# A change to a kernel

A Trainium2 kernel in raw Bass. Each change is traced through the code before it is run; then its result is given, and at the end why.

## The inputs

From the reference program:

~~~python
D_MODEL = 1024
BATCH = 1
SEQ = 256
DEPTH = 2
N_A = DEPTH // 2
N_B = DEPTH - N_A
N_DENSE = (DEPTH + 1) // 2
N_MOE = DEPTH // 2
N_MEM = 256
M_HEADS = 4
M_HEAD_DIM = 64
M_W = M_HEADS * M_HEAD_DIM
A_HEADS = 4
A_QK_DIM = 96
A_V_DIM = 192
A_CHUNK = 64
A_QK_W = A_HEADS * A_QK_DIM
A_V_W = A_HEADS * A_V_DIM
A_IN = 2 * A_QK_W + 2 * A_V_W + 2 * A_HEADS + M_W
MIX_A = A_V_W + M_W
B_HEADS = 6
Q_LORA = 384
KV_LORA = 256
QK_NOPE = 128
QK_ROPE = 64
V_HEAD = 128
B_QK_HEAD = QK_NOPE + QK_ROPE
B_IN = Q_LORA + M_W
MIX_B = B_HEADS * V_HEAD + M_W
ROPE_THETA = 10000.0
Q_BLOCK = 128
D_FF = 3584
N_EXPERTS = 8
TOP_K = 2
EPS = 1e-6
kernel_name = "yoco_mlstm_mla_memory_moe_block"
~~~

The reference program's inputs, by name, type and shape:

~~~text
x: float32 [1, 256, 1024]
mem: float32 [1, 256, 1024]
positions: int32 [1, 256]
a_norm: float32 [1, 1024]
a_w_in: float32 [1, 1024, 2568]
a_gate_bias: float32 [1, 8]
a_head_norm: float32 [1, 768]
a_w_out: float32 [1, 1024, 1024]
b_norm: float32 [1, 1024]
b_w_in: float32 [1, 1024, 640]
b_q_a_norm: float32 [1, 384]
b_w_uq: float32 [1, 384, 1152]
b_q_head_norm: float32 [1, 192]
b_w_out: float32 [1, 1024, 1024]
kv_norm: float32 [1024]
w_dkv: float32 [1024, 320]
kv_a_norm: float32 [256]
w_ukv: float32 [256, 1536]
k_head_norm: float32 [192]
mem_norm: float32 [2, 1024]
mem_w_kv: float32 [2, 1024, 512]
mem_q_norm: float32 [2, 64]
mem_k_norm: float32 [2, 64]
ffn_norm: float32 [2, 1024]
dense_w_gate_up: float32 [1, 1024, 7168]
dense_w_down: float32 [1, 3584, 1024]
moe_router: float32 [1, 1024, 8]
moe_w_gate_up: float32 [1, 8, 1024, 7168]
moe_w_down: float32 [1, 8, 3584, 1024]
~~~

## The kernel

This version passes the check below. Parts that the changes do not touch are left out, as marked.

~~~python
from contextlib import ExitStack
import numpy as np
import concourse.bass as bass
from concourse import mybir
ALU = mybir.AluOpType
ACT = mybir.ActivationFunctionType
AX = mybir.AxisListType
F32 = mybir.dt.float32
FR = mybir.dt.float32r
I32 = mybir.dt.int32
U32 = mybir.dt.uint32
P = 128
# ... lines 13 to 16 left out
CAP = 128
NEG = -float(2.0 ** 100)
ROPE_THETA = 10000.0
def build(nc, T, out):
    SEQ, D = T["x"].shape[1:]
    NT = SEQ // P
    KD = D // P
# ... lines 24 to 32 left out
    QKH = T["b_q_head_norm"].shape[1]
    BH = T["b_w_uq"].shape[2] // QKH
# ... lines 35 to 38 left out
    NE = T["moe_router"].shape[2]
# ... lines 40 to 53 left out
    KH = KD // 2
# ... lines 55 to 115 left out
    with ExitStack() as ctx:
# ... lines 117 to 119 left out
        def S(name):
            if name not in sems:
                sems[name] = ctx.enter_context(nc.semaphore(name))
            return sems[name]
        PS = ctx.enter_context(nc.psum_tensor("PS", [P, 8, 512], F32))
# ... lines 125 to 131 left out
        xres = sb("xres", [P, NT, D])
        with nc.sbuf_tensor("gatr", [P, 8, SEQ], FR) as gatr:
            pass
        xn = sb("xn", [P, NT, D])
# ... lines 136 to 140 left out
        ones = sb("ones", [P, P])
# ... lines 142 to 148 left out
        before = sb("before", [P, P])
# ... lines 150 to 159 left out
        rx = sb("rx", [P, NT])
# ... lines 161 to 242 left out
        Sx = carve(o, NT, CAP); o += NT * CAP
# ... lines 244 to 247 left out
        iota = carve(o, CAP); o += CAP
        iotai = arena[:, o:o + CAP].bitcast(I32); o += CAP
        m8 = carve(o, NT, 8); o += NT * 8
        idxf = carve(o, NT, 8); o += NT * 8
        idx8 = arena[:, o:o + NT * 8].bitcast(U32).rearrange("p (a b) -> p a b", a=NT); o += NT * 8
        oh1 = carve(o, NT, NE); o += NT * NE
        oh2 = carve(o, NT, NE); o += NT * NE
        picked = carve(o, NT + 1, NE); o += (NT + 1) * NE
        first_slot = carve(o, CAP); o += CAP
        key = carve(o, NT); o += NT
        ranks = carve(o, NT, NE); o += NT * NE
# ... lines 259 to 281 left out
        NORMS = ["x0", "mem", "mq0", "mk0", "hm", "mk1", "x1", "x2", "ckv", "cq", "mq1", "kh", "qh0", "qh1", "qh2", "x3a", "x3b"]
        nidx = {n: i for i, n in enumerate(NORMS)}
# ... lines 284 to 294 left out
        SUMMED = {"x1": (1, 3), "x2": (4, 6), "x3a": (7,), "x3b": (9,)}
        KEPT = {"x0": rx, "mem": rm, "x1": rx, "x2": rx, "ckv": rkv, "cq": rcq, "x3a": rx[:, 0:1], "x3b": rx[:, 1:2]}
        OWN_SUMS = ("mem", "x0", "x1", "x2", "ckv", "cq", "x3a", "x3b")
# ... lines 298 to 301 left out
        def sums(name):
            return sumsq[:, nidx[name] % 2, :]
# ... lines 304 to 325 left out
        def bcast(ap, n):
            return bass.AP(ap.tensor, ap.offset, [list(d) for d in ap.ap] + [[0, n]])
        gcol = {}
        at = 0
        for name, n in (("a_norm", KD), ("b_norm", KD), ("kv_norm", KD), ("mem0", KD), ("mem1", KD), ("ffn0", KD),
                        ("ffn1", KD), ("head", avw // P), ("q_a", QL // P), ("kv_a", KVL // P),
# ... lines 332 to 360 left out
        def front_cut(n):
# ... lines 362 to 370 left out
            k0, g = w // nk, gcol[of[part]] + int(half) * KH
            return [(src[:, k * k0:(k + 1) * k0], hi[:, k * k0:(k + 1) * k0], lo[:, k * k0:(k + 1) * k0], gains[:, g + k:g + k + 1])
                    for k in range(nk)]
        def over(ap, n):
            dims = [list(d) for d in ap.ap]
            return bass.AP(ap.tensor, ap.offset, dims[:1] + [[0, n]] + dims[1:])
# ... lines 377 to 390 left out
        def _(sp):
            def fill_big(h, view):
                k, n = view.shape[1:]
                sp.dma_start(ring[:, h * SLOT:h * SLOT + k * n].rearrange("p (k n) -> p k n", k=k), view).then_inc(S(f"slot_full{h}"), 16)
            def fill_ffn(h, gu, dn, n):
                for view, k, ks, ns in ffn_parts(gu, dn, n):
                    dst = ring[:, h * SLOT:(h + 1) * SLOT].rearrange("p (k n) -> p k n", k=k)
                    sp.dma_start(dst[:, ks, ns], view).then_inc(S(f"slot_full{h}"), 16)
            for t in range(NT):
                sp.dma_start(xres[:, t], x_d[t * P:(t + 1) * P]).then_inc(S(f"x_in{t}"), 16)
            for part in range(2):
                w0, view = FIRST[part], stream[0][1][:, 2 * part:2 * part + 2, :]
                sp.dma_start(ring[:, w0].rearrange("p (k n) -> p k n", k=2), view).then_inc(S("first_in" if part == 0 else f"slot_full{place[0]}"), 16)
            sp.wait_ge(S("x_in0"), 16)
# ... lines 405 to 407 left out
            sp.dma_start(bias_i[:, :], gb[0:AH]).then_inc(S("bias_in"), 16)
            sp.dma_start(bias_f[:, :], gb[AH:2 * AH]).then_inc(S("bias_in"), 16)
            for t in range(NT):
                sp.dma_start(memS[:, t], mem_d[t * P:(t + 1) * P]).then_inc(S(f"mem_in{t}"), 16)
            for n in (3, 4, 5):
                fill_big(place[n], stream[n][1])
            sp.dma_start(posi[:, :], T["positions"][0].rearrange("(t p) -> p t", p=P),
                         allow_slow_non_contiguous=True).then_inc(S("pos_in"), 16)
            sp.dma_start(router[:, :, :], rows(T["moe_router"][0])).then_inc(S("router_in"), 16)
            for w, v in enumerate((T["k_head_norm"], T["b_q_head_norm"][0])):
                sp.dma_start(hg[:, w * QKH:(w + 1) * QKH], bass.AP(v.tensor, v.offset, [[0, P]] + [list(d) for d in v.ap])).then_inc(S("hg_in"), 16)
            for n, (name, view) in enumerate(stream):
                if n < SLOTS:
                    continue
                sp.wait_ge(S("lows"), n - SLOTS + 1)
# ... lines 423 to 426 left out
            def fill_expert(h, gu, dn, b, q):
                dst = ring[:, h * SLOT:(h + 1) * SLOT].rearrange("p (k n) -> p k n", k=2)
                for view, ks, ns in expert_parts(gu, dn, b, q):
                    sp.dma_start(dst[:, ks, ns], view).then_inc(S(f"slot_full{h}"), 16)
            def load_expert(i, gu, dn, dn_before):
                for b in range(NBE):
                    if is_first(i) and b == 5:
                        sp.wait_ge(S("table_in"), 32 + 32 * NT)
                        for n in range(2):
                            sp.dma_start(raw[:, n], table_d[n * CAP:(n + 1) * CAP, :]).then_inc(S("raw_in"), 16)
                    if not is_first(i) and b == 1:
                        sp.wait_ge(S("slots"), i)
                        sp.dma_start(raw[:, 1], table_d.rearrange("(a s) c -> a s c", s=CAP)[bass.ds(i + 1, 1), :, :].rearrange("a s c -> (a s) c")).then_inc(S("raw_in"), 16)
                    for q in range(6):
# ... lines 441 to 443 left out
                        sp.wait_ge(S("lows"), upto(i, PERE, ECUT + m - SLOTS + 1))
# ... lines 445 to 450 left out
            def weights_of(e):
                return [w[0][bass.ds(e, 1), :, :].rearrange("e d n -> (e d) n") for w in (T["moe_w_gate_up"], T["moe_w_down"])]
# ... lines 453 to 455 left out
            with sp.Fori(1, NE) as e:
                gu, dn = weights_of(e)
                load_expert(e, gu, dn, weights_of(e - 1)[1])
            sp.wait_ge(S("routed"), 1)
            more = sp.value_load(cnt_i[0:1, 0:1], min_val=0, max_val=PASSES - 1)
            with sp.If(more > 0):
                with sp.Fori(1, more + 1) as p:
                    load_expert(p * NE, gu0, dn0, dn_end)
                    with sp.Fori(1, NE) as e:
                        gu, dn = weights_of(e)
                        load_expert(p * NE + e, gu, dn, weights_of(e - 1)[1])
            for q in (4, 5):
                m = q - 6
                h = (E0 + m) % SLOTS
# ... lines 470 to 476 stand in the diff
        @block.gpsimd
        def _(pool):
            c = S("consts")
            pool.memset(ones[:, :], 1.0).then_inc(c, 1)
            pool.memset(ident[:, :], 0.0).then_inc(c, 1)
            pool.memset(nhalf[:, :], -0.5).then_inc(c, 1)
            pool.wait_ge(c, 3)
            pool.affine_select(out=ident[:, :], in_=ident[:, :], compare_op=ALU.not_equal, fill=1.0, base=0,
# ... lines 485 to 495 left out
            def rstd_of(name):
                e, g = nidx[name], groups(name)
                if e > 1:
                    pool.wait_ge(S("scaled"), e - 1)
                pool.wait_ge(S("sums"), e + 1)
                pool.tensor_scalar(meansq[:, e % 2, 0:g], sums(name)[:, 0:g], EPS, None, ALU.add).then_inc(S("mean_eps"), 1)
# ... lines 502 to 513 left out
            pool.affine_select(out=before[:, :], in_=ones[:, :], compare_op=ALU.is_gt, fill=0.0, base=0,
# ... lines 515 to 526 left out
            pool.tensor_scalar(mask_kq[:, :], before[:, :], -2.0, 1.0, ALU.mult, ALU.add).then_inc(c, 1)
# ... lines 528 to 533 left out
            for t in range(NT):
                pool.dma_start(xn[:, t], bass.AP(g1.tensor, g1.offset, [[0, P]] + [list(d) for d in g1.ap])).then_inc(S("g1_in"), 16)
            pool.wait_ge(S("att_out"), 1)
            pool.iota(iotai, pattern=[[1, CAP]], base=0, channel_multiplier=0).then_inc(S("iota"), 1)
            pool.wait_ge(S("iota"), 1)
            pool.tensor_copy(iota, iotai).then_inc(S("iota"), 1)
            pool.iota(tok_i, pattern=[[P, NT]], base=0, channel_multiplier=1).then_inc(S("iota"), 1)
            pool.wait_ge(S("iota"), 3)
            pool.tensor_copy(tok_f, tok_i).then_inc(S("iota"), 1)
            pool.wait_ge(S("iota"), 4)
            pool.tensor_scalar(first_slot, iota, 1.0, None, ALU.add).then_inc(S("iota"), 1)
            pool.memset(blank[:, :, 0], 0.0).then_inc(S("iota"), 1)
            pool.tensor_copy(blank[:, :, 1], iota[0:NC + 1]).then_inc(S("iota"), 1)
            pool.tensor_scalar(blank[:, :, 2], iota[0:NC + 1], float(SEQ), None, ALU.add).then_inc(S("iota"), 1)
            pool.wait_ge(S("iota"), 8)
            pool.dma_start(table_d.rearrange("(a s) c -> a s c", s=CAP), blank).then_inc(S("table_in"), 16)
            pool.dma_start(acc[SEQ:SEQ + CAP].rearrange("s (a n) -> s a n", n=P), over(ones[0:CAP, :], KD)).then_inc(S("table_in"), 16)
            rstd_of("x3a")
            rstd_of("x3b")
            pool.wait_ge(S("x_sum"), 9)
            for t in range(NT):
                pool.dma_start(acc[t * P:(t + 1) * P], xres[:, t]).then_inc(S("stored"), 16)
            pool.wait_ge(S("x3_gained"), 1)
            for t in range(NT):
                pool.dma_start(xg[t * P:(t + 1) * P], xn[:, t]).then_inc(S("stored"), 16)
            pool.wait_ge(S("stored"), 32 * NT)
            def fetch_rows(i):
                pool.wait_ge(S("slots"), i + 1)
                pool.tensor_tensor(pause, nhalf[0:1, 0:1], nhalf[0:1, 0:1], ALU.mult).then_inc(S("fetching"), 1)
                pool.indirect_dma_start(xs, None, xg, bass.IndirectOffsetOnAxis(ap=slot_tok[:, 0:1], axis=0)).then_inc(S("rows_in"), 16)
            def put_rows(n):
                pool.wait_ge(S("y_out"), n)
                pool.tensor_tensor(pause2, nhalf[0:1, 0:1], nhalf[0:1, 0:1], ALU.mult).then_inc(S("putting"), 1)
                pool.indirect_dma_start(acc, bass.IndirectOffsetOnAxis(ap=put_tok[:, 0:1], axis=0), ys, None,
                                        compute_op=ALU.add).then_inc(S("scattered"), 16)
# ... lines 569 to 572 left out
            for n in range(2 * NT):
                pool.indirect_dma_start(table_d, bass.IndirectOffsetOnAxis(ap=place_i[:, n:n + 1], axis=0), pay[:, n // NT, n % NT], None).then_inc(S("table_in"), 16)
# ... lines 575 to 581 left out
            for t in range(NT):
                pool.dma_start(xres[:, t], acc[t * P:(t + 1) * P]).then_inc(S("stored"), 16)
            pool.drain()
        @block.scalar
        def _(act):
            def square(name):
                e, (v, dst, w) = nidx[name], nview[name]
                if e > 1:
                    act.wait_ge(S("rstds"), e - 1)
                if name not in OWN_SUMS:
                    if squares_no[name] > 1:
                        act.wait_ge(S("sums"), e)
                    nc.scalar.activation(sq_of(name), v, ACT.Square, scale=float(w) ** -0.5).then_inc(S("squares"), 1)
# ... lines 595 to 597 left out
                junk = {"mem": mflat, "x3a": mflat, "x3b": mflat[:, D:2 * D], "cq": xflat[:, 1024:2048]}.get(name, xflat)
                for g in range(groups(name)):
# ... lines 600 to 603 left out
                    if name in SUMMED:
                        act.wait_ge(S("x_sum"), SUMMED[name][g])
                    last = nc.scalar.activation(junk[:, g * w:(g + 1) * w], v[:, g], ACT.Square, scale=float(w) ** -0.5, accum_out=sums(name)[:, g:g + 1])
                last.then_inc(S("sums"), 1)
            def y_out():
                nc.scalar.activation(ys, PS[0:CAP, 4:6, :].rearrange("p a n -> p (a n)"), ACT.Copy, scale=gate[:, 0:1]).then_inc(S("y_out"), 1)
            def x_high(i):
                if is_first(i):
                    for half, (there, done) in enumerate((("half_gathered", "half_xhi"), ("gathered", "xhi_ready"))):
                        act.wait_ge(S(there), 1)
                        nc.scalar.activation(xhi[:, half * KH:(half + 1) * KH, xe_], PS[:, 6 + half, 0:KH * CAP].rearrange("p (k n) -> p k n", n=CAP),
                                             ACT.Copy).then_inc(S(done), 1)
                    return
                act.wait_ge(S("gathered"), i + 1)
                nc.scalar.activation(xhi[:, :, xe_], PS[:, 6:8, 0:4 * CAP].rearrange("p a (k n) -> p a k n", n=CAP),
                                     ACT.Copy).then_inc(S("xhi_ready"), 1)
            def hi_of(n, r=None):
# ... lines 621 to 623 left out
                nc.scalar.activation(whi[:, (FFN0 + n) % CUTS, :], ring[:, h * SLOT:(h + 1) * SLOT], ACT.Copy).then_inc(S("highs"), 1)
            def block(b, r=None):
# ... lines 626 to 628 left out
                for t in range(NT):
                    last = nc.scalar.activation(sil[:, t], PS[:, gu_bank(b) + t, 0:FB], ACT.Silu, scale=rx[:, t:t + 1])
# ... lines 631 to 638 left out
                nc.scalar.activation(hidden(b)[0], turned_hidden(b), ACT.Copy).then_inc(S("h_high"), 1)
# ... lines 640 to 647 left out
            def expert_hi(i, b, q):
# ... lines 649 to 651 left out
                nc.scalar.activation(whi[:, j, :], ring[:, h * SLOT:(h + 1) * SLOT], ACT.Copy).then_inc(S("highs"), 1)
            def hidden_high(n):
                act.wait_ge(S("h_turned"), n)
                nc.scalar.activation(hhiE, PS[:, 3, 0:4 * CAP].rearrange("p (c s) -> p c s", c=4), ACT.Copy).then_inc(S("h_high"), 1)
# ... lines 656 to 689 left out
            def mem_turned(l, tb):
                for b in range(2):
                    act.wait_ge(S("mem_pt"), 4 * l + 2 * b + 1)
                    nc.scalar.activation(mPT[:, b, 0:2].rearrange("p h m q -> p (h m q)"), PS[:, tb + 2 * b, :],
                                         ACT.Copy).then_inc(S("mem_pt_even"), 1)
# ... lines 695 to 701 left out
            def split_high(turned, done, gain_name, turn, bank, pair):
                act.wait_ge(S(turned), turn + 1)
                for k in (2 * pair, 2 * pair + 1):
                    s = k_gain(gain_name, k)
                    last = nc.scalar.activation(xhi[:, k, :], PS[:, bank, (k % 2) * SEQ:(k % 2 + 1) * SEQ], ACT.Copy,
                                                scale=1.0 if s is None else s)
                last.then_inc(S(done), 1)
            def memory_keys(l):
                act.wait_ge(S("through"), through(f"memkv{l}.1"))
                act.wait_ge(S("scaled"), nidx["mem"] + 1)
                for t in range(NT):
                    nc.scalar.activation(kS[:, t], PS[:, t, 0:MW], ACT.Copy, scale=rm[:, t:t + 1]).then_inc(S("kS"), 1)
# ... lines 714 to 722 left out
            act.dma_start(grow[0:KD, :], T["a_norm"][0].rearrange("(k p) -> k p", p=P)).then_inc(S("a_gain_in"), 16)
            act.wait_ge(S("consts"), 3)
# ... lines 725 to 728 left out
            nc.scalar.activation(whi[:, 0, FIRST[0]], ring[:, FIRST[0]], ACT.Copy).then_inc(S("first_high"), 1)
            act.wait_ge(S(f"slot_full{place[0]}"), filled_at[0])
            nc.scalar.activation(whi[:, 0, FIRST[1]], ring[:, FIRST[1]], ACT.Copy).then_inc(S("highs"), 1)
# ... lines 732 to 738 left out
            for b in range(4):
                act.wait_ge(S("mem_t"), b + 1)
                nc.scalar.activation(memhi[:, 2 * b:2 * b + 2, :].rearrange("p a s -> p (a s)"), PS[:, b, :], ACT.Copy).then_inc(S("mem_high"), 1)
            front_hi(3)
            act.wait_ge(S("through"), through("gmq.1"))
            act.wait_ge(S("scaled"), nidx["x0"] + 1)
# ... lines 745 to 748 left out
            act.wait_ge(S("sums"), nidx["mem"] + 1)
# ... lines 750 to 765 left out
            nc.scalar.activation(gt, gt, ACT.Exp, scale=-1.0).then_inc(S("gate_in"), 1)
# ... lines 767 to 770 left out
            for b in range(2):
                last = nc.scalar.activation(qT[0:AQ, 2 * b:2 * b + 2, :], PS[0:AQ, 6 + b, :].rearrange("p (h s) -> p h s", h=2), ACT.Copy)
# ... lines 773 to 776 left out
            nc.scalar.activation(gem, gm, ACT.Exp, scale=-1.0).then_inc(S("gate_in"), 1)
# ... lines 778 to 813 left out
            act.wait_ge(S("scaled"), nidx["x1"] + 1)
# ... lines 815 to 819 left out
            def spread(dst, banks, w, r, sem):
                for t in range(NT):
                    last = nc.scalar.activation(dst[:, t], PS[:, banks[t], 0:w], ACT.Copy, scale=r[:, t:t + 1])
                last.then_inc(S(sem), 1)
            def latent_high(turned, done, dst, banks, gain):
                act.wait_ge(S(turned), 1)
                for k in range(dst.shape[1]):
                    last = nc.scalar.activation(dst[:, k, :], PS[:, banks[k // 2], (k % 2) * SEQ:(k % 2 + 1) * SEQ], ACT.Copy,
                                                scale=gains[:, gcol[gain] + k:gcol[gain] + k + 1])
# ... lines 829 to 831 left out
            def keys_values(g, banks):
                act.wait_ge(S("through"), through(f"ukv{g}"))
                for t in range(NT):
                    src = PS[:, banks[t], :].rearrange("p (h a n) -> p h a n", h=2, a=2)
                    nc.scalar.activation(kF4[:, t, 2 * g:2 * g + 2], src[:, :, 0], ACT.Copy, scale=rkv[:, t:t + 1])
                    last = nc.scalar.activation(vF[:, t, 2 * g:2 * g + 2], src[:, :, 1], ACT.Copy, scale=rkv[:, t:t + 1])
                last.then_inc(S("kv_out"), 1)
            def queries(g, banks):
                act.wait_ge(S("through"), through(f"uq{g}"))
                for t in range(NT):
                    last = nc.scalar.activation(qF4[:, t, 2 * g:2 * g + 2], PS[:, banks[t], 0:QW].rearrange("p (h n) -> p h n", h=2), ACT.Copy,
                                                scale=rcq[:, t:t + 1])
                last.then_inc(S("q_out"), 1)
            def query_squares(g):
                act.wait_ge(S("q_out"), g + 1)
                nc.scalar.activation(qsq[:, :, 2 * g:2 * g + 2], qF4[:, :, 2 * g:2 * g + 2], ACT.Square, scale=float(QKH) ** -0.5).then_inc(S("q_squares"), 1)
            for pair in range(4):
                act.wait_ge(S("x2_t"), pair + 1)
                nc.scalar.activation(xhi[:, 2 * pair:2 * pair + 2, :].rearrange("p a s -> p (a s)"), PS[:, pair, :], ACT.Copy).then_inc(S("x2_high"), 1)
# ... lines 851 to 853 left out
            act.wait_ge(S("scaled"), nidx["x2"] + 1)
            act.wait_ge(S("through"), through("dkv.1"))
            spread(zS, (4, 5), KVL + ROPE, rx, "zS")
# ... lines 857 to 859 left out
            for t in range(NT):
                last = nc.scalar.activation(sqF[:, 512 + t * ROPE:512 + (t + 1) * ROPE], zS[:, t, KVL:KVL + ROPE], ACT.Square,
                                            scale=float(QKH) ** -0.5, accum_out=ksum[:, t:t + 1])
# ... lines 863 to 865 left out
            spread(cqS, (6, 7), QL, rx, "cqS")
# ... lines 867 to 871 left out
            act.wait_ge(S("sums"), nidx["cq"] + 1)
            spread(mqS1, (0, 1), MW, rx, "mqS")
# ... lines 874 to 877 left out
            act.wait_ge(S("scaled"), nidx["ckv"] + 1)
# ... lines 879 to 884 left out
            nc.scalar.activation(ksq, kF.rearrange("p c n -> p (c n)"), ACT.Square, scale=float(QKH) ** -0.5).then_inc(S("k_squares"), 1)
            front_hi(item["uq2"])
            act.wait_ge(S("scaled"), nidx["cq"] + 1)
# ... lines 888 to 896 left out
            def turned_out(u):
# ... lines 898 to 900 left out
                nc.scalar.activation(dst, PS[:, KQB[u], :].rearrange("p (h s) -> p h s", h=2), ACT.Copy,
                                     scale=gkq[:, 0:1] if who == "k" else 1.0).then_inc(S("kq_even"), 1)
# ... lines 903 to 907 left out
            def head_exp(h):
                act.wait_ge(S("att_max"), h + 1)
                for t, (c0, c1) in enumerate(((0, P), (P, 3 * P))):
                    c = t * BH + h
                    last = nc.scalar.activation(Pb[:, h, c0:c1], PS[:, h, c0:c1], ACT.Exp, bias=sbias[:, c:c + 1],
                                                scale=rqs[:, c:c + 1], accum_out=ssum[:, c:c + 1])
                last.then_inc(S("att_exp"), 1)
            def weights_out(u, n):
                act.wait_ge(S("att_pt"), u + 1)
                nc.scalar.activation(PT.rearrange("p a b -> p (a b)")[:, 512 * u:512 * u + n], PS[:, PTB[u], 0:n],
                                     ACT.Copy).then_inc(S("att_pt_act"), 1)
            act.wait_ge(S("scaled"), nidx["qh2"] + 1)
# ... lines 920 to 928 left out
            front_hi(item["bout2"])
            expert_hi(0, 0, 0)
            square("x3a")
            def x3_out(t, turned):
                act.wait_ge(S("x3_t"), turned)
                nc.scalar.activation(xT[:, 0:KH, t * P:(t + 1) * P], PS[:, 2 * t, :].rearrange("p (k n) -> p k n", n=P),
                                     ACT.Copy).then_inc(S("x3_even"), 1)
            x3_out(0, 1)
# ... lines 937 to 944 stand in the diff
            expert_hi(0, 0, CUTS - 1)
            x_high(0)
            expert(0)
            act.wait_ge(S("routed"), 1)
            more = act.value_load(cnt_i[0:1, 0:1], min_val=0, max_val=PASSES - 1)
            with act.Fori(1, more * NE + (NE - 1)) as i:
                expert(i)
            expert(more * NE + (NE - 1), last=True)
            for q in (4, 5):
# ... lines 954 to 957 left out
                nc.scalar.activation(whi[:, (ECUT + m) % CUTS, :], ring[:, h * SLOT:(h + 1) * SLOT], ACT.Copy).then_inc(S("highs"), 1)
                if q == 4:
                    act.wait_ge(S("h_turned"), more * (NE * NBE) + (NE * NBE + NB))
                    nc.scalar.activation(xhi[:, 0:4, xe_], PS[:, 3, 0:4 * CAP].rearrange("p (c s) -> p c s", c=4), ACT.Copy).then_inc(S("h_high"), 1)
            for half in range(2):
                act.wait_ge(S("y_last"), half + 1)
                nc.scalar.activation(ys[:, half * HD:(half + 1) * HD], PS[0:CAP, 4 + half, :], ACT.Copy, scale=gate[:, 0:1]).then_inc(S("y_half"), 1)
        @block.tensor
        def _(pe):
# ... lines 967 to 996 left out
            def project(name, banks, xh, xl, turned=None):
                nk, w = stream[item[f"{name}.0"]][1].shape[1:]
                for half in range(KD // nk):
                    n = item[f"{name}.{half}"]
                    j = n % CUTS
                    parts = [(half * KH + kk, t, slice(t * P, (t + 1) * P), slice(kk * w, (kk + 1) * w)) for kk in range(nk) for t in range(NT)]
# ... lines 1003 to 1014 left out
                    for k, t, x_, c in parts:
                        if n == 0 and k % 2 == 0 and t == 0:
                            pe.wait_ge(S("lows" if k else "first_low"), 1)
                        last = mm(PS[:, banks[t], 0:w], lhsT=xh[:, k, x_], rhs=wlo[:, j, c], start=False,
                                  stop=(not turned and k == KD - 1))
                    if turned:
                        for k, t, x_, c in parts:
                            if k % 2 == 0 and t == 0:
                                pe.wait_ge(S(f"{turned}_low"), k // 2 + 1)
                            last = mm(PS[:, banks[t], 0:w], lhsT=xl[:, k, x_], rhs=whi[:, j, c], start=False, stop=(k == KD - 1))
                    last.then_inc(S("through"), 1)
            def keep_warm(bank, n):
                for _ in range(n):
                    mm(PS[:, bank, 0:2 * P], lhsT=identr[:, :], rhs=over(identr[:, :], 2), start=True, stop=True, skip_group_check=True)
# ... lines 1029 to 1085 left out
            pe.wait_ge(S("consts"), 1)
            for _ in range(3):
                mm(PS[:, 6, 0:P], lhsT=ones[:, :], rhs=ones[:, :], start=True, stop=True, skip_group_check=True)
            pe.wait_ge(S("ident"), 1)
            pe.wait_ge(S("masks_r"), 1)
            keep_warm(6, 8)
            for t in range(NT):
                pe.wait_ge(S(f"x_in{t}"), 16)
                for pair in range(4):
                    last = turn_pair(xres, 2 * pair, t, pair)
                    if t == NT - 1:
                        last.then_inc(S("x0_t"), 1)
                if t == 0:
                    pe.wait_ge(S("a_gain_in"), 16)
                    tr(PS[:, 7, 0:KD], grow[0:KD, :]).then_inc(S("gains_t"), 1)
            keep_warm(6, 3)
# ... lines 1102 to 1136 left out
            pe.wait_ge(S("consts"), 10)
# ... lines 1138 to 1140 left out
            def decay_arg(h):
# ... lines 1142 to 1145 left out
                mm(two, lhsT=identr[:, :], rhs=mask2, start=False, stop=True, skip_group_check=True).then_inc(S("decay_arg"), 1)
# ... lines 1147 to 1167 left out
            pe.wait_ge(S("scaled"), nidx["mk0"] + 1)
# ... lines 1169 to 1189 left out
            pe.wait_ge(S("scaled"), nidx["mk1"] + 1)
# ... lines 1191 to 1197 left out
            pe.wait_ge(S("x_sum"), 1)
# ... lines 1199 to 1201 left out
            for pair in range(4):
                pe.wait_ge(S("x_sum"), 2 + pair // 2)
                turn_pair(xres, 2 * pair, 1, X1B[pair]).then_inc(S("x1_t"), 1)
# ... lines 1205 to 1208 left out
            def gate_up(b, r=None):
                if b > 1:
                    pe.wait_ge(S("h_ready"), count(r, 1, b))
                for h in range(2):
# ... lines 1213 to 1231 left out
                    for k in range(KH):
                        for t in range(NT):
                            x_ = slice(t * P, (t + 1) * P)
                            last = three(PS[:, gu_bank(b) + t, :], xhi[:, h * KH + k, x_], xlo[:, h * KH + k, x_], whi[:, j, k * W:(k + 1) * W],
                                         wlo[:, j, k * W:(k + 1) * W], h == 0 and k == 0, h == 1 and k == KH - 1)
# ... lines 1237 to 1281 left out
            pe.wait_ge(S("x_sum"), 4)
            for pair in range(4):
                turn_pair(xres, 2 * pair, 0, pair)
            for pair in range(4):
                pe.wait_ge(S("x_sum"), 5 + pair // 2)
                turn_pair(xres, 2 * pair, 1, pair).then_inc(S("x2_t"), 1)
# ... lines 1288 to 1298 left out
            pe.wait_ge(S("scaled"), nidx["mq1"] + 1)
# ... lines 1300 to 1319 left out
            pe.wait_ge(S("scaled"), nidx["kh"] + 1)
# ... lines 1321 to 1338 left out
            def scores(g):
                for h in (2 * g, 2 * g + 1):
                    two = PS[:, h, 0:4 * P].rearrange("p (a n) -> p a n", a=2)[:, :, 0:P]
                    mm(PS[:, h, P:3 * P], lhsT=qTn[:, h, P:2 * P], rhs=kTn[:, h, :], start=True, stop=False, skip_group_check=True)
                    mm(PS[:, h, 0:P], lhsT=qTn[:, h, 0:P], rhs=kTn[:, h, 0:P], start=False, stop=False, skip_group_check=True)
                    mm(two, lhsT=identr[:, :], rhs=over(maskr[:, :], 2), start=False, stop=False, skip_group_check=True)
                kr, qr = K_PAIR[g], Q_PAIR[g]
                for t, c0, c1 in ((0, 0, P), (1, P, 3 * P)):
                    for a in range(2):
                        half = slice(a * ROPE, (a + 1) * ROPE)
                        last = mm(PS[:, 2 * g + a, c0:c1], lhsT=rT[half, qr, t * P:(t + 1) * P], rhs=rT[half, kr, 0:c1 - c0], start=False, stop=True,
                                  skip_group_check=True)
# ... lines 1351 to 1394 left out
                turn_mixed("b", "mixb_t", pair)
            for t in range(NT):
                last = project_mixed("bout", "mixb", BORDER, 0, t)
            last.then_inc(S("through"), 1)
            project_mixed("bout", "mixb", BORDER, 1, 0)
            project_mixed("bout", "mixb", BORDER, 2, 0).then_inc(S("projected"), 1)
            project_mixed("bout", "mixb", BORDER, 1, 1).then_inc(S("through"), 1)
            def turn_x3(t, half):
# ... lines 1403 to 1411 stand in the diff
                    last.then_inc(S("logits"), 1)
            pe.wait_ge(S("x_sum"), 7)
            turn_x3(0, 0)
            turn_x3(0, 1).then_inc(S("x3_t"), 1)
            project_mixed("bout", "mixb", BORDER, 2, 1, "projected").then_inc(S("through"), 1)
            pe.wait_ge(S("router_gained"), 1)
            pe.wait_ge(S("x_sum"), 8)
            turn_x3(1, 0).then_inc(S("x3_t"), 1)
            route(0, 0)
            pe.wait_ge(S("x_sum"), 9)
# ... lines 1422 to 1449 stand in the diff
                m = expert_item(i, b, q)
                first = is_first(i)
                if first and b == 0 and q == 2:
                    pe.wait_ge(S("xlo_ready"), 1)
                if b == 0 and q == 0:
                    pe.wait_ge(S("half_xhi") if first else S("xhi_ready"), 1 if first else i + 1)
                    pe.wait_ge(S("highs"), upto(i, PERE, ECUT + m + 1))
                    for out_, xh, xl, c0, begin, end in parts:
# ... lines 1458 to 1474 left out
            def expert_gate_up(i, b, between=None):
                for q in range(4):
                    if q == 1 and between:
                        between()
# ... lines 1479 to 1482 left out
            def expert_down(i, b, f, between=None):
                for q in (4, 5):
                    if q == 5 and between:
                        between()
# ... lines 1487 to 1495 left out
            def turn_rows():
                for k in range(KD):
                    last = tr(PS[:, 6 + k // 4, (k % 4) * CAP:(k % 4 + 1) * CAP], xs[:, k * P:(k + 1) * P])
                last.then_inc(S("gathered"), 1)
            def expert(i, last=False):
                first = is_first(i)
                for b in range(NBE):
# ... lines 1503 to 1506 left out
                    if b > 0:
# ... lines 1508 to 1510 left out
                        if last and b == NBE - 1:
                            expert_down(i, b, b - 1, between=lambda: turn_expert(i * NBE + (NB + NBE)))
# ... lines 1513 to 1523 left out
            pe.wait_ge(S("h_low"), more * (NE * NBE) + (NE * NBE + NB))
            for q, halves in ((4, (0, 1)), (5, (0,)), (5, (1,))):
                pe.wait_ge(S("lows"), more * (NE * PERE) + (NE * PERE + ECUT + q - 5))
                j = (ECUT + q - 6) % CUTS
                for hh in halves:
                    for kk in range(2):
                        c, c0 = 2 * (q - 4) + kk, kk * D + hh * HD
                        y_last = three(PS[0:CAP, 4 + hh, :], xhi[:, c, xe_], xlo[:, c, xe_], whi[:, j, c0:c0 + HD], wlo[:, j, c0:c0 + HD],
# ... lines 1532 to 1538 stand in the diff
        @block.vector
        def _(dve):
            v = nc.vector
            chain = [0]
            def then(ins):
                chain[0] += 1
                ins.then_inc(S("dve_step"), 1)
                dve.wait_ge(S("dve_step"), chain[0])
            def norm(name, meanwhile=None):
                e, (src, dst, w), g = nidx[name], nview[name], groups(name)
                dst = src if dst is None else dst
                if name not in OWN_SUMS:
                    dve.wait_ge(S("squares"), squares_no[name])
                    v.tensor_reduce(shaped(sums(name), name), sq_of(name), AX.X, ALU.add).then_inc(S("sums"), 1)
# ... lines 1553 to 1555 left out
                if name in KEPT:
                    v.tensor_copy(KEPT[name][:, :], rstd[:, e % 2, 0:g]).then_inc(S("scaled"), 1)
                    return
                last = v.tensor_tensor(dst, src, bcast(shaped(rstd[:, e % 2, :], name), w), ALU.mult)
                last.then_inc(S("scaled"), 1)
# ... lines 1561 to 1565 left out
            def block(b, r=None):
# ... lines 1567 to 1569 left out
                for t in range(NT):
                    last = v.scalar_tensor_tensor(out=hn[:, t], in0=PS[:, gu_bank(b) + t, FB:2 * FB], scalar=rx[:, t:t + 1], in1=sil[:, t],
# ... lines 1572 to 1605 left out
            def gates():
                dve.wait_ge(S("gate2_exp"), 1)
                then(v.tensor_scalar(gt2[:, 4:6], gt2[:, 2:4], 1.0, None, ALU.add))
                then(v.reciprocal(gt2[:, 6:8], gt2[:, 4:6]))
                then(v.tensor_tensor(gt2[:, 8:10], gt2[:, 6:8], gt2[:, 2:4], ALU.mult))
                ends = [list(d) for d in ranks.ap]
                both = bass.AP(oh1.tensor, oh1.offset, ends[:1] + [[NT * NE, 2], [NE, NT], [1, NE]])
                then(v.tensor_tensor(hits, both, bass.AP(ranks.tensor, ranks.offset, ends[:1] + [[0, 2], [NE, NT], [1, NE]]), ALU.mult))
                then(v.tensor_reduce(place_at[:, 0].rearrange("p (c t) -> p c t", c=2), hits, AX.X, ALU.add))
                then(v.tensor_scalar(place_at[:, 1], place_at[:, 0], float(CAP), float((NE - 1) * CAP), ALU.is_ge, ALU.mult))
                then(v.tensor_tensor(place_at[:, 2], place_at[:, 0], place_at[:, 1], ALU.add))
                then(v.scalar_tensor_tensor(out=place_at[:, 1].rearrange("p (c t) -> p c t", c=2), in0=bass.AP(idxf.tensor, idxf.offset, ends[:1] + [[1, 2], [NE, NT]]),
                                            scalar=float(CAP), in1=place_at[:, 2].rearrange("p (c t) -> p c t", c=2), op0=ALU.mult, op1=ALU.add))
                then(v.tensor_copy(place_i, place_at[:, 1]))
                v.tensor_copy(pay[:, :, :, 0], gt2[:, 6:10].rearrange("p (c t) -> p c t", c=2))
                for w in (1, 2):
                    last = v.tensor_copy(pay[:, :, :, w], over(tok_f, 2))
                last.then_inc(S("gates"), 1)
            def next_dispatch(i, last):
                if isinstance(i, int):
                    dve.wait_ge(S("raw_in"), 32)
                    then(v.tensor_copy(gate, raw[:, 0, 0:1]))
                    then(v.tensor_copy(put_tok, raw[:, 0, 2:3]))
                    return
                dve.wait_ge(S("putting"), i)
                dve.wait_ge(S("scattered"), i * 16)
                then(v.tensor_copy(gate, gate_next))
                then(v.tensor_copy(put_tok, put_next))
                if last:
# ... lines 1635 to 1641 stand in the diff
            def gathered(i):
                if is_first(i):
                    for half, (there, done) in enumerate((("half_xhi", "half_xlo"), ("xhi_ready", "xlo_ready"))):
                        dve.wait_ge(S(there), 1)
                        ks = slice(half * KH, (half + 1) * KH)
                        v.tensor_tensor(xlo[:, ks, xe_], PS[:, 6 + half, 0:KH * CAP].rearrange("p (k n) -> p k n", n=CAP),
                                        xhi[:, ks, xe_].bitcast(F32), ALU.subtract).then_inc(S(done), 1)
                    return
# ... lines 1650 to 1652 left out
            def expert(i, last=False):
# ... lines 1654 to 1684 left out
                if not last:
                    gathered(i + 1)
            def sum_half(t, half):
                xv = xres[:, t, half * HD:(half + 1) * HD]
                v.tensor_tensor(xv, PS[:, 4 + 2 * t + half, :], xv, ALU.add).then_inc(S("x_sum"), 1)
            def sum_tile(t):
                xv = xres[:, t].rearrange("p (a b) -> p a b", a=2)
                v.tensor_tensor(xv, PS[:, 4 + 2 * t:6 + 2 * t, :], xv, ALU.add).then_inc(S("x_sum"), 1)
# ... lines 1693 to 1726 left out
            def values_out(half, banks):
                dve.wait_ge(S("through"), through(f"v{half}.1"))
                for t in range(NT):
                    last = v.tensor_scalar(v1[:, t, 2 * half:2 * half + 2, 0:AV], PS[:, banks[t], 0:hv].rearrange("p (h n) -> p h n", h=2),
                                           rx[:, t:t + 1], None, ALU.mult)
# ... lines 1732 to 1745 left out
            v.tensor_copy(gains[:, 0:KD], PS[:, 7, 0:KD]).then_inc(S("gains"), 1)
# ... lines 1747 to 1766 left out
            v.tensor_copy(gains[:, KD:NG], PS[:, 7, KD:NG]).then_inc(S("gains"), 1)
# ... lines 1768 to 1775 left out
            dve.wait_ge(S("consts"), 10)
# ... lines 1777 to 1786 left out
            then(v.tensor_tensor_scan(gG, gone, glf, 0.0, ALU.mult, ALU.add))
            then(v.tensor_tensor(ga, gi, gG, ALU.subtract))
            then(v.tensor_tensor_scan(gM, ga, ga, 0.0, ALU.max, ALU.max))
            v.tensor_tensor(gm, gG, gM, ALU.add).then_inc(S("gate_steps"), 1)
# ... lines 1791 to 1795 left out
            for t in range(NT):
                last = v.tensor_scalar(kN[:, t], PS[:, t, 0:aqw], rx[:, t:t + 1], None, ALU.mult)
# ... lines 1798 to 1840 left out
            dve.wait_ge(S("scaled"), nidx["hm"] + 1)
# ... lines 1842 to 1884 left out
            for c in part:
                then(v.scalar_tensor_tensor(out=rot[:, 0], in0=rot[:, 1], scalar=-c, in1=rot[:, 0], op0=ALU.mult, op1=ALU.add))
            v.tensor_scalar(rot[:, 2], rot[:, 0], HALF_TURN, -HALF_TURN, ALU.min, ALU.max)
            then(v.tensor_scalar(rot[:, 3], rot[:, 0], float(np.pi / 2), None, ALU.add))
            then(v.tensor_scalar(rot[:, 1], rot[:, 3], float(np.pi), -TWO_PI, ALU.is_gt, ALU.mult))
            then(v.tensor_tensor(rot[:, 3], rot[:, 3], rot[:, 1], ALU.add))
# ... lines 1891 to 1899 left out
            def per_head(ap, n):
                dims = [list(d) for d in ap.ap]
                return bass.AP(ap.tensor, ap.offset, dims[:-1] + [[0, n]] + dims[-1:])
            def per_tile(ap):
                dims = [list(d) for d in ap.ap]
                return bass.AP(ap.tensor, ap.offset, dims[:1] + [[0, NT]] + dims[1:])
# ... lines 1906 to 1918 left out
            dve.wait_ge(S("consts"), 10)
# ... lines 1920 to 1932 left out
            v.tensor_tensor(router[:, :, :], router[:, :, :], bcast(gains[:, g:g + KD], NE), ALU.mult).then_inc(S("router_gained"), 1)
# ... lines 1934 to 1941 left out
            then(v.tensor_tensor(krot[:, :, :], krot[:, :, :], kt, ALU.add))
# ... lines 1943 to 1956 left out
            e = nidx["kh"]
            ks = sums("kh")[:, 0:NT * BH]
            then(v.tensor_reduce(ks, ksq.rearrange("p (c n) -> p c n", n=NOPE), AX.X, ALU.add))
            dve.wait_ge(S("k_rope_sum"), 1)
            ks4 = ks.rearrange("p (t h) -> p t h", t=NT)
            v.tensor_tensor(ks4, ks4, bcast(ksum[:, :], BH), ALU.add).then_inc(S("sums"), 1)
# ... lines 1963 to 1970 left out
            last.then_inc(S("scaled"), 1)
            rq4 = rqs[:, :].rearrange("p (t h) -> p t h", t=NT)
            def query_sums(g):
                name = f"qh{g}"
                dve.wait_ge(S("q_squares"), g + 1)
                v.tensor_reduce(shaped(sums(name), name), qsq[:, :, 2 * g:2 * g + 2], AX.X, ALU.add).then_inc(S("sums"), 1)
            def query_scale(g):
                name = f"qh{g}"
                e = nidx[name]
                dve.wait_ge(S("rstds"), e + 1)
                v.tensor_scalar(rq4[:, :, 2 * g:2 * g + 2], shaped(rstd[:, e % 2, :], name), float(QKH) ** -0.5, None,
                                ALU.mult).then_inc(S("scaled"), 1)
# ... lines 1983 to 1992 left out
            v.tensor_tensor(qR, qR, tmp, ALU.add).then_inc(S("q_roped"), 1)
# ... lines 1994 to 2013 left out
            dve.wait_ge(S("scaled"), nidx["qh2"] + 1)
# ... lines 2015 to 2046 left out
            def x3_out(t, turned):
                dve.wait_ge(S("x3_t"), turned)
                v.tensor_copy(xT[:, KH:KD, t * P:(t + 1) * P], PS[:, 2 * t + 1, :].rearrange("p (k n) -> p k n", n=P)).then_inc(S("x3_odd"), 1)
            def x3_gain(t):
                return v.scalar_tensor_tensor(out=xn[:, t], in0=xres[:, t], scalar=rx[:, t:t + 1], in1=xn[:, t], op0=ALU.mult, op1=ALU.mult)
            dve.wait_ge(S("projected"), 5)
            sum_tile(0)
            x3_out(0, 1)
            norm("x3a")
            dve.wait_ge(S("scaled"), nidx["x3a"] + 1)
            dve.wait_ge(S("g1_in"), 16 * NT)
            x3_gain(0)
            dve.wait_ge(S("projected"), 6)
# ... lines 2060 to 2092 stand in the diff
            then(v.tensor_scalar(gt2[:, 11:12], gt2[:, 10:11], float(CAP), None, ALU.is_gt))
            for q in range(2, PASSES):
                then(v.scalar_tensor_tensor(out=gt2[:, 11:12], in0=gt2[:, 10:11], scalar=float(q * CAP), in1=gt2[:, 11:12],
                                            op0=ALU.is_gt, op1=ALU.add))
            v.tensor_copy(cnt_i[:, :], gt2[:, 11:12]).then_inc(S("routed"), 1)
            expert_lo(0, 0, 1)
            gathered(0)
            expert_lo(0, 0, CUTS - 1)
            expert(0)
# ... lines 2102 to 2117 left out
            for n, (half, t) in enumerate(PLACED):
                dve.wait_ge(S("y_last"), 3 + n)
                xv = xres[:, t, half * HD:(half + 1) * HD]
                v.tensor_tensor(xv, PS[:, (6, 7, 0, 1)[n], :], xv, ALU.add).then_inc(S("x_sum"), 1)
# ... lines 2122 to 2139 left out
~~~

## The check

Each version is built for the chip and then run in the instruction-level simulator with its race detector on. The run must end, and the outputs must be finite and agree with the reference within bounds. A version can fail by a data race, a semaphore race, a deadlock, NaN or inf, wrong values, a read of memory that it has not written, or a refusal by the build. The simulator fills memory that was never written with NaN and refuses most reads of bytes that still belong to an earlier tile.

## Change 1, to the kernel above

~~~diff
--- before.py
+++ after.py
@@ -470,7 +470,7 @@
                 sp.wait_ge(S("lows"), more * (NE * PERE) + (NE * PERE + ECUT + m - SLOTS + 1))
                 fill_expert(h, None, dn_end, NBE - 1, q)
             for n, (half, t) in enumerate(PLACED):
-                sp.wait_ge(S("x_sum"), 10 + n)
+                sp.wait_ge(S("x_sum"), 11 + n)
                 cols_ = slice(half * HD, (half + 1) * HD)
                 sp.dma_start(out[0][t * P:(t + 1) * P, cols_], xres[:, t, cols_]).then_inc(S("rows_out"), 16)
             sp.wait_ge(S("rows_out"), 16 * len(PLACED))
@@ -937,8 +937,10 @@
             expert_hi(0, 0, 1)
             square("x3b")
             x3_out(1, 2)
+            act.wait_ge(S("x_sum"), 10)
+            act.wait_ge(S("scaled"), nidx["x3b"] + 1)
+            nc.scalar.activation(xn[:, 1], xn[:, 1], ACT.Copy, scale=rx[:, 1:2]).then_inc(S("x3_gained"), 1)
             act.wait_ge(S("top2"), 1)
-            act.wait_ge(S("scaled"), nidx["x3b"] + 1)
             for t in range(NT):
                 last = nc.scalar.activation(gt2[:, 2 + t:3 + t], gt2[:, t:t + 1], ACT.Exp, scale=rx[:, t:t + 1])
             last.then_inc(S("gate2_exp"), 1)
@@ -1403,9 +1405,11 @@
                 for k in range(half * KH, (half + 1) * KH):
                     last = tr(PS[:, 2 * t + half, (k % KH) * P:(k % KH + 1) * P], xres[:, t, k * P:(k + 1) * P])
                 return last
-            def route(t, half):
+            def route(t, half, between=None):
                 pe.wait_ge(S("x3_odd" if half else "x3_even"), t + 1)
                 for k in range(half * KH, (half + 1) * KH):
+                    if between and k == half * KH + KH // 2:
+                        between()
                     last = mm(PS[:, 4 + t, 0:P], lhsT=xT[:, k, t * P:(t + 1) * P], rhs=over(router[:, k, :], P // NE),
                               start=(k == 0), stop=(k == KD - 1))
                 if half:
@@ -1422,28 +1426,31 @@
             turn_x3(1, 1).then_inc(S("x3_t"), 1)
             route(0, 1)
             route(1, 0)
-            route(1, 1)
-            keep_warm(6, 12)
-            pe.wait_ge(S("consts"), 11)
-            pe.wait_ge(S("chosen"), 1)
-            both = picked[:, 0:NT].rearrange("p t n -> p (t n)")
-            times = P // (NT * NE)
-            mm(PS[:, 3, 0:P], lhsT=before[:, :], rhs=over(both, times), start=True, stop=False, skip_group_check=True)
-            mm(PS[:, 3, 0:P].rearrange("p (r t n) -> p r t n", t=NT, n=NE)[:, :, 1, :], lhsT=ones[:, :], rhs=over(picked[:, 0], times), start=False, stop=True,
-               skip_group_check=True).then_inc(S("ranks"), 1)
-            mm(PS[:, 5, 0:P], lhsT=ones[:, :], rhs=over(both, times), start=True, stop=True).then_inc(S("counts"), 1)
-            def gather():
-                for k in range(KD):
-                    for t in range(NT):
-                        last = mm(PS[:, 6 + k // 4, (k % 4) * CAP:(k % 4 + 1) * CAP], lhsT=xn[:, t, k * P:(k + 1) * P],
-                                  rhs=Sx[:, t, :], start=(t == 0), stop=(t == NT - 1))
-                    if k == KH - 1:
-                        last.then_inc(S("half_gathered"), 1)
-                last.then_inc(S("gathered"), 1)
-            keep_warm(2, 4)
+            times = P // NE
+            def rank_first():
+                pe.wait_ge(S("consts"), 11)
+                pe.wait_ge(S("chosen"), 1)
+                mm(PS[:, 4, 0:P], lhsT=before[:, :], rhs=over(picked[:, 0], times), start=True, stop=True, skip_group_check=True).then_inc(S("ranks"), 1)
+            route(1, 1, rank_first)
+            keep_warm(2, 2)
+            def gather(t, ks):
+                for k in ks:
+                    last = mm(PS[:, 6 + k // KH, (k % KH) * CAP:(k % KH + 1) * CAP], lhsT=xn[:, t, k * P:(k + 1) * P], rhs=Sx[:, t, :],
+                              start=(t == 0 and k % KH == 0), stop=(t == NT - 1), skip_group_check=True)
+                return last
             pe.wait_ge(S("dispatch"), 1)
+            gather(0, range(KD - 2))
+            pe.wait_ge(S("chosen"), 2)
+            mm(PS[:, 3, 0:P], lhsT=before[:, :], rhs=over(picked[:, 1], times), start=True, stop=False, skip_group_check=True)
+            mm(PS[:, 3, 0:P], lhsT=ones[:, :], rhs=over(picked[:, 0], times), start=False, stop=True, skip_group_check=True).then_inc(S("ranks"), 1)
+            mm(PS[:, 5, 0:P], lhsT=ones[:, :], rhs=over(picked[:, 0:NT].rearrange("p t n -> p (t n)"), times // NT), start=True,
+               stop=True).then_inc(S("counts"), 1)
+            gather(0, range(KD - 2, KD))
+            keep_warm(2, 3)
+            pe.wait_ge(S("dispatch"), 2)
             pe.wait_ge(S("x3_gained"), 1)
-            gather()
+            gather(1, range(KH)).then_inc(S("half_gathered"), 1)
+            gather(1, range(KH, KD)).then_inc(S("gathered"), 1)
             pe.wait_ge(S("routed"), 1)
             more = pe.value_load(cnt_i[0:1, 0:1], min_val=0, max_val=PASSES - 1)
             def expert_cut(i, b, q, j, parts):
@@ -1532,7 +1539,7 @@
                                        False, c == 3)
                 if q == 5:
                     y_last.then_inc(S("y_last"), 1)
-            pe.wait_ge(S("dispatch"), 3)
+            pe.wait_ge(S("dispatch"), 4)
             for n, (half, t) in enumerate(PLACED):
                 pe.wait_ge(S("y_half"), half + 1)
                 mm(PS[:, (6, 7, 0, 1)[n], :], lhsT=Sx[0:CAP, t, :], rhs=ys[:, half * HD:(half + 1) * HD], start=True, stop=True).then_inc(S("y_last"), 1)
@@ -1635,7 +1642,7 @@
                     for t in range(NT):
                         part = v.tensor_scalar(put_at[:, t:t + 1], put_next, float(t * P), None, ALU.subtract)
                     part.then_inc(S("dispatch"), 1)
-                    dve.wait_ge(S("dispatch"), 2)
+                    dve.wait_ge(S("dispatch"), 3)
                     for t in range(NT):
                         part = v.tensor_scalar(Sx[:, t], iota, put_at[:, t:t + 1], None, ALU.is_equal)
                     part.then_inc(S("dispatch"), 1)
@@ -2060,33 +2067,36 @@
             sum_half(1, 0)
             dve.wait_ge(S("through"), through("bout2"))
             sum_half(1, 1)
+            dve.wait_ge(S("x_sum"), 9)
+            v.tensor_tensor(xn[:, 1], xres[:, 1], xn[:, 1], ALU.mult).then_inc(S("x_sum"), 1)
             x3_out(1, 3)
+            tn = [list(d) for d in iota.ap][:1]
+            rank_of = (PS[:, 4, 0:NE], PS[:, 3, 0:NE])
             def choose(t):
                 dve.wait_ge(S("logits"), t + 1)
                 logits = PS[:, 4 + t, 0:NE]
                 then(v.max(m8[:, t], logits))
-                return v.max_index(idx8[:, t], m8[:, t], logits)
+                then(v.max_index(idx8[:, t], m8[:, t], logits))
+                then(v.tensor_copy(idxf[:, t], idx8[:, t]))
+                then(v.tensor_tensor(bass.AP(oh1.tensor, oh1.offset + t * NE, tn + [[NT * NE, 2], [1, NE]]),
+                                     bass.AP(iota.tensor, iota.offset, tn + [[0, 2], [1, NE]]),
+                                     bass.AP(idxf.tensor, idxf.offset + t * 8, tn + [[1, 2], [0, NE]]), ALU.is_equal))
+                return v.tensor_tensor(picked[:, t], oh1[:, t], oh2[:, t], ALU.add)
+            def put_slot(t):
+                then(v.scalar_tensor_tensor(out=key[:, t:t + 1], in0=rank_of[t][:, 0:1], scalar=1.0, in1=picked[:, t, 0:1], op0=ALU.add, op1=ALU.mult))
+                return v.tensor_scalar(Sx[:, t], first_slot, key[:, t:t + 1], None, ALU.is_equal)
             dve.wait_ge(S("iota"), 8)
-            choose(0)
+            choose(0).then_inc(S("chosen"), 1)
             norm("x3b")
-            dve.wait_ge(S("scaled"), nidx["x3b"] + 1)
-            x3_gain(1).then_inc(S("x3_gained"), 1)
-            then(choose(1))
-            then(v.tensor_copy(idxf, idx8))
-            tn = [list(d) for d in iota.ap][:1]
-            then(v.tensor_tensor(bass.AP(oh1.tensor, oh1.offset, tn + [[NT * NE, 2], [NE, NT], [1, NE]]),
-                                 bass.AP(iota.tensor, iota.offset, tn + [[0, 2], [0, NT], [1, NE]]),
-                                 bass.AP(idxf.tensor, idxf.offset, tn + [[1, 2], [NE, NT], [0, NE]]), ALU.is_equal))
-            v.tensor_tensor(picked[:, 0:NT], oh1, oh2, ALU.add).then_inc(S("chosen"), 1)
+            dve.wait_ge(S("ranks"), 1)
+            put_slot(0).then_inc(S("dispatch"), 1)
+            choose(1).then_inc(S("chosen"), 1)
             v.tensor_tensor(gt2[:, 0:NT], m8[:, :, 1], m8[:, :, 0], ALU.subtract).then_inc(S("top2"), 1)
-            dve.wait_ge(S("ranks"), 1)
-            dve.wait_ge(S("chosen"), 1)
-            rank = PS[:, 3, 0:NT * NE].rearrange("p (t n) -> p t n", t=NT)
-            then(v.scalar_tensor_tensor(out=key, in0=rank[:, :, 0], scalar=1.0, in1=picked[:, 0:NT, 0], op0=ALU.add, op1=ALU.mult))
+            dve.wait_ge(S("ranks"), 2)
+            dve.wait_ge(S("chosen"), 2)
+            put_slot(1).then_inc(S("dispatch"), 1)
             for t in range(NT):
-                last = v.tensor_scalar(Sx[:, t], first_slot, key[:, t:t + 1], None, ALU.is_equal)
-            last.then_inc(S("dispatch"), 1)
-            then(v.tensor_copy(ranks, rank))
+                then(v.tensor_copy(ranks[:, t], rank_of[t]))
             dve.wait_ge(S("counts"), 1)
             then(v.tensor_reduce(count_e, PS[:, 5, 0:NT * NE].rearrange("p (t n) -> p n t", t=NT), AX.X, ALU.add))
             then(v.tensor_reduce(gt2[:, 10:11], count_e, AX.X, ALU.max))
~~~

### Trace

1. Hunks in order.
 - SP: the final output waits on `x_sum` go from 10+n to 11+n.
 - ACT: a new in-place Copy on `xn[:, 1]` with scale `rx[:, 1:2]` takes over the `x3_gained` increment. It waits for `x_sum` 10 and for `scaled` of x3b.
 - PE `route`: gains a `between` callback at k = KH + KH//2.
 - PE routing: rank of tile 0 goes to bank 4, rank of tile 1 to bank 3, counts to bank 5. The gather is split by token tile into banks 6 and 7, and keep_warm uses bank 2.
 - PE tail and `next_dispatch`: `dispatch` waits go 3 to 4 and 2 to 3.
 - DVE: `xn[:, 1]` is multiplied early and increments `x_sum`. `choose` covers one tile whole, `put_slot` is per tile, and `ranks` is copied per tile.

2. `x_sum` count. Half and tile sums bring it to 7 (`sum_tile(0)`), 8 and 9 (`sum_half(1, 0)` and `sum_half(1, 1)`). The new multiply makes it 10, and the four PLACED sums make 11 to 14. SP waits 11, 12, 13, 14 for n = 0..3, each after the matching DVE sum. Could waits at 9 on PE, Pool or ACT (`SUMMED` x3b) be met by the new increment instead? No: DVE waits for 9 before issuing it, so 9 is always reached by the half sums.

3. The early multiply, `v.tensor_tensor(xn[:, 1], xres[:, 1], xn[:, 1], ALU.mult)`. It reads `xres[:, 1]`, written by the two half sums. The Trainium skill's VectorE page says the drain does not make a same-engine read-after-write safe, so a wait is needed. `dve.wait_ge(S("x_sum"), 9)` supplies it. The gain row in `xn[:, 1]` arrives by a Pool DMA, and `dve.wait_ge(S("g1_in"), 16 * NT)` (32) stands earlier on the same queue. The output coincides with an input element for element, at fp32 in SBUF, which is legal.

4. ACT scaling. Who writes `rx[:, 1:2]`? `norm("x3b")` copies it through KEPT and increments `scaled`; ACT waits `nidx["x3b"] + 1`. The DVE product is covered by `x_sum` 10. Later readers of `xn[:, 1]` are Pool's store to `xg` and the PE gather of tile 1; both wait for `x3_gained` 1, now raised by this ACT instruction. The product equals x·g·r instead of x·r·g, only a rounding difference.

 What of `xn[:, 0]`, whose writer `x3_gain(0)` has no increment? DVE is FIFO and later DVE instructions raise `x_sum` 10 after many stepped waits and `sum_half` waits. ACT's `x3_gained` follows that, so Pool is ordered. PE reads `xn[:, 0]` after `dispatch` 1, which is later still on DVE.

5. Deadlock check around the callback.
 - PE: `route(0, 1)` raises `logits` 1. `route(1, 0)` needs `x3_even` 2, which ACT gives after square x3b and before its new waits. `route(1, 1)` needs `x3_odd` 2, given by DVE `x3_out(1, 3)`, which needs `x3_t` 3 from the earlier `turn_x3(1, 1)`.
 - At k = 6, PE waits for `chosen` 1. At `choose(0)` DVE waits for `logits` 1 and `iota` 8.
 - DVE `norm("x3b")` needs Pool's rstd, which needs ACT's sums. ACT issues that square before anything new.
 - DVE then waits `ranks` 1, available from k = 6. `choose(1)` needs `logits` 2, after k = 7.
 - PE `gather(0, …)` needs `dispatch` 1, given before `choose(1)`. PE then waits `chosen` 2, and raises `ranks` 2, which DVE needs for `put_slot(1)` and `dispatch` 2.
 - ACT waits for `top2` after its Copy; DVE gives it after `choose(1)`, which does not need ACT's Copy.

 The chain has no cycle.

6. Banks. Bank 4 held the tile 0 logits; they are read by max and max_index, each stepped, before `chosen` 1. The rank write into bank 4 comes after. Meanwhile the open group of `route(1, 1)` lives in bank 5, so the start flag in bank 4 clears nothing of it. DVE reads bank 4 in `put_slot(0)` while PE writes 5 or 2: no collision.

 Bank 3 held transposed tile 1, read by DVE before `x3_odd` 2, which PE waited on. Bank 5 receives counts after `chosen` 2, hence after `choose(1)` has read it. Bank 2 was read by ACT before `x3_even` 2, which `route(1, 0)` waited on. Banks 6 and 7 were read by the half sums before `x_sum` 9.

 DVE copies bank 4 and bank 3 into `ranks` before `routed`; PE enters the experts only after `routed`.

7. Written bits in the gather. With KH = 4, start is set at t = 0 for k = 0 (bank 6, columns 0:128) and k = 4 (bank 7). k = 1, 2, 3 then meet cleared bits at columns 128:512 and overwrite; k = 5 does likewise. After the rank and count matmuls in banks 3 and 5, k = 6 and 7 write columns 256:512 of bank 7, still clear. At t = 1 no start occurs, all bits are set, and every block adds. This matches the PSUM page's rule of one `first_mm` per bank with disjoint columns. `half_gathered` follows k = 0..3 of tile 1, `gathered` k = 4..7. ACT then reads bank 6 while PE writes bank 7.

8. Shapes and arithmetic. `times` = 128/8 = 16, so `over(picked[:, 0], 16)` gives 128 columns. The counts use 16//2 = 8 repeats of 16 columns, also 128, in (t, n) order, as the reduce reads them. Tile 1's rank is before·picked1 + ones·picked0 over all columns, the same sum as the old strided add.

 The one-hot address: `oh1.offset + t*NE` with step NT*NE = 16 reaches `oh2`, carved right behind. `idxf.offset + t*8` with step 1 gives the top two indices. Each link inside `choose` goes through `then`.

9. Same-engine hazards in `put_slot`. `picked[:, t, 0]` is written by an instruction that raises `chosen`, without a step wait. For t = 0, DVE waits for `ranks` 1, which PE raises only after `chosen` 1. For t = 1, `dve.wait_ge(S("chosen"), 2)` closes it. `key` is stepped before the `Sx` compare. The scalar_tensor_tensor takes one PSUM input only. The `top2` subtraction reads `m8`, both halves already stepped.

 Does the write of `picked[:, 1]` overlap PE reading `picked[:, 0]`? Different bytes. `Sx[:, 1]` is written while PE reads `Sx[:, 0]`, again different bytes.

10. `dispatch`: 1 and 2 from `put_slot`, 3 from `put_at`, 4 from the final `Sx`. DVE waits 3 and PE waits 4. `gates()` finds complete `ranks` through stepped copies, and `oh1`/`oh2` complete for both tiles.

11. Open point: `oh1`, `idxf` and `picked[:, 0]` are now written before `norm("x3b")`, while ACT may be writing `mflat[:, D:2 * D]`. Where `mflat` lies is in lines left out. `m8` and `idx8` from the same carve were already written at that moment, which hints at no overlap but does not prove it.

12. Weighing. No fault was found in the counts, banks, bits or waits. The riskiest new access is the split gather accumulating in banks 6 and 7 across other groups; it is closed by `start=(t == 0 and k % KH == 0)` with the waits `dispatch` 2 and `x3_gained` 1. The forecast is a pass, with the unseen placement of `mflat` as the remaining doubt.

Verdict before the run: it passes the check (chance of passing: 86 in 100).

### Result

The version passed the check. It also gave the right result on a Trainium2 chip.

## Why change 1 passed

A near version deadlocked:

~~~text
DeadlockException: Deadlock detected!
simulate(): machine quiescent with 15 timeline(s) still parked — deadlock:
  The program has branches, so an instruction said to be still to come may never run.
  Core 0: PE is stuck at I-5346 (EventSemaphore, just before kernel.py:1433): consts (Sem122) is 11 and must be >= 12. Everything found on this core that adds to it has run; PL I-1781 (TensorScalarPtr, kernel.py:527) is the last i
~~~

From that version to this one:

~~~diff
--- before.py
+++ after.py
@@ -1429,9 +1429,8 @@
             times = P // NE
             def rank_first():
-                pe.wait_ge(S("consts"), 12)
+                pe.wait_ge(S("consts"), 11)
                 pe.wait_ge(S("chosen"), 1)
                 mm(PS[:, 4, 0:P], lhsT=before[:, :], rhs=over(picked[:, 0], times), start=True, stop=True, skip_group_check=True).then_inc(S("ranks"), 1)
-            route(1, 1)
-            rank_first()
+            route(1, 1, rank_first)
             keep_warm(2, 2)
             def gather(t, ks):
~~~

The place most easily broken is the new callback inside `route(1, 1, rank_first)`. It makes PE wait in the middle of an open accumulation group. At k = 6 it waits for `consts` 11 and `chosen` 1. The message supplies the limit: `consts` stops at 11, everything found on the core that adds to it has run, and the last increment is Pool's `TensorScalarPtr`, by its place the printed `mask_kq` line. A wait for 11 is therefore met. It also covers `before`, which Pool writes ahead of that line and the rank matmul reads. The near version asked for 12, so PE parked for ever. Likely the rest followed: `ranks` 1 was never raised, and DVE's `put_slot(0)` sits behind it.

The same message leaves call placement open, since the near version also ran `route(1, 1)` whole before `rank_first()`. The code answers that. `chosen` 1 needs `logits` 1 and `iota` 8, both free of `route(1, 1)`, as are the waits ahead of them on DVE. The rank matmul starts in bank 4 while the open group is in bank 5, so by the PSUM page its start flag clears nothing there. The rule comes from the code and message: a `wait_ge` passes only if increments that do not depend on what the waiter issues behind that wait reach its value. The chip result is reported separately as right.

The trace in hindsight. The forecast was right. Step 5 decided it, but its list of waits at k = 6 names only `chosen` 1 and omits `consts` 11, the very wait that hung the near version. "The chain has no cycle" was therefore reached with one wait unexamined.

Step 4 is false in "after many stepped waits": from `x3_gain(0)` to the multiply that raises `x_sum` 10 there is no `then`. There are plain waits on `projected` 6, on `through` and on `x_sum` 9, with the two `sum_half` calls; DVE's FIFO order carries the claim.

Step 11 rested on left-out lines. The pass, with the race detector on, settles the `mflat` doubt for the simulator's run. The bank, `dispatch` and `x_sum` counts recount correctly.

To carry over. When a change moves a group of matmuls into a callback inside another accumulation, list every semaphore wait that moves with it, setup counters such as `consts` included, and check that its writers reach each value without anything the waiting engine issues behind that wait.
